# A change to a kernel

A Trainium2 kernel in Tile for eight cores. Each change is traced through the code before it is run; then its result is given, and at the end why.

## The inputs

From the reference program:

~~~python
D_MODEL = 1024
BATCH = 1
SEQ = 256
DEPTH = 2
CHUNK = 64
PLE_DIM = 256
N_MIXERS = 2
N_LAYERS_A = (DEPTH + 1) // 2
N_LAYERS_B = DEPTH // 2
EPS = 1e-6
GMLP_BLOCK = 128
GMLP_DIM = 2 * D_MODEL
GMLP_GROUPS = 8
GMLP_GROUP_DIM = GMLP_DIM // GMLP_GROUPS
MLSTM_INNER = 2 * D_MODEL
MLSTM_HEADS = 8
MLSTM_HEAD_DIM = MLSTM_INNER // MLSTM_HEADS
MLSTM_CONV = 4
QKV_BLOCK = 4
QKV_NBLK = MLSTM_INNER // QKV_BLOCK
D_FF = 2816
N_EXPERTS = 8
TOP_K = 2
kernel_name = 'hybrid_gmlp_mlstm_moe_streaming'
~~~

The reference program's inputs, by name, type and shape, before any split over the cores:

~~~text
x: bfloat16 [1, 256, 1024]
p: bfloat16 [2, 1, 256, 256]
norm_mix: bfloat16 [2, 1024]
norm_ffn: bfloat16 [2, 1024]
norm_ple: bfloat16 [2, 1024]
norm_final: bfloat16 [1024]
ga_w_in: bfloat16 [1, 1024, 4096]
ga_ln_g: bfloat16 [1, 2048]
ga_ln_b: bfloat16 [1, 2048]
ga_w_s: bfloat16 [1, 8, 128, 128]
ga_b_s: bfloat16 [1, 8, 128]
ga_w_out: bfloat16 [1, 2048, 1024]
mb_w_in: bfloat16 [1, 1024, 4096]
mb_conv_w: bfloat16 [1, 4, 2048]
mb_conv_b: bfloat16 [1, 2048]
mb_wq: bfloat16 [1, 512, 4, 4]
mb_wk: bfloat16 [1, 512, 4, 4]
mb_wv: bfloat16 [1, 512, 4, 4]
mb_w_gate: bfloat16 [1, 6144, 16]
mb_b_gate: bfloat16 [1, 16]
mb_norm_g: bfloat16 [1, 2048]
mb_skip: bfloat16 [1, 2048]
mb_w_out: bfloat16 [1, 2048, 1024]
fd_w_gate: bfloat16 [1, 1024, 2816]
fd_w_up: bfloat16 [1, 1024, 2816]
fd_w_down: bfloat16 [1, 2816, 1024]
fe_router: bfloat16 [1, 1024, 8]
fe_w_gate: bfloat16 [1, 8, 1024, 2816]
fe_w_up: bfloat16 [1, 8, 1024, 2816]
fe_w_down: bfloat16 [1, 8, 2816, 1024]
ple_w_proj: bfloat16 [2, 256, 1024]
ple_w_gate: bfloat16 [2, 1024, 1024]
~~~

## The kernel

This version passes the check below. Parts that the changes do not touch are left out, as marked.

~~~python
import concourse.bass as bass
from concourse import mybir
C8 = ("core_a", "core_b", "hbm")
GROUPS = [list(range(8))]
BF = mybir.dt.bfloat16
F32 = mybir.dt.float32
I32 = mybir.dt.int32
ALU = mybir.AluOpType
ACT = mybir.ActivationFunctionType
AX = mybir.AxisListType
EPS = 1e-6
CAP = 128
CAP1 = 100
PBYTES = 46 * 1024
REGIONS = {
    "a": "x_tok h_tok x_oc vg uT ctb vh gT gt1 lbf bsf onf rsw lbr bsr ws wT aT sg0 sg1 vst vsr t1_0 t1_1",
    "b": "zc zt sxT xcT qT kT va xmT gpart grecv zer tri Mr W PT hn oT o1 gs sgx",
    "c": "x5g e5 embg x6g th6 s6 hs y esg0 esg1 eat0 eat1 xgf htb hb hrt sel selw swT rtf x5t x6 iota lgr ext osel osw oyb oat osg oswT",
}
def input_shard_spec():
    return {
        "norm_ffn": (None, C8),
# ... lines 23 to 47 left out
def kernel(tc, ins, outs):
    nc = tc.nc
    V, A, P, T, S = nc.vector, nc.scalar, nc.gpsimd, nc.tensor, nc.sync
    out = outs[0]
    from contextlib import ExitStack
    with ExitStack() as st:
# ... lines 54 to 57 left out
        def ps(shape, dt=F32):
            return pp.tile(shape, dt, name="ps", tag="ps")
        slots, cursor = {}, {"p": 0, "a": 0, "b": 0, "c": 0}
        region = {n: r for r, names in REGIONS.items() for n in names.split()}
        def sbt(shape, dt, name, tag=None):
            size = 2 if dt == BF else 4
            for d in shape[1:]:
                size *= d
            size = (size + 31) // 32 * 32
            key = tag or name
            if key not in slots:
                r = region.get(key, "p")
                slots[key] = (cursor[r] + (0 if r == "p" else PBYTES), size)
                cursor[r] += size
                assert r != "p" or cursor[r] <= PBYTES, cursor
            off, cap = slots[key]
            assert size <= cap, name
            return sb.tile(shape, dt, name=name, offset=off)
        def wtile(shape, off, name):
            return wp.tile(shape, BF, name=name, offset=off)
        pend = []
        def load(o, i):
            d = S.dma_start(out=o, in_=i)
            for g in pend:
                tc.add_manual_dep(
                    d.ins, g.ins.name,
                    mybir.DependencyInfo(mybir.DependencyClass.Sync, mybir.DependencyReason.DATA), reason="pace")
            return d
        def gate(inst):
            pend.clear()
            pend.append(inst)
# ... lines 89 to 118 left out
        def preload(func):
            A.activation(out=warm[:], in_=epst[:], func=func)
        def busy_pe(n):
            wps = ps([128, 512])
            for _ in range(n):
                T.matmul(wps[:], lhsT=ones[:], rhs=wsrc[:], start=True, stop=True)
        preload(ACT.Sqrt)
        busy_pe(5)
        ws = sbt([128, 128], BF, "ws")
        P.dma_start(out=ws[:], in_=ins["ga_w_s"][0, 0])
# ... lines 129 to 162 left out
        def load_fd():
            load(fdg[:], ins["fd_w_gate"][0].rearrange("(c p) f -> p c f", p=128))
            load(fdu[:], ins["fd_w_up"][0].rearrange("(c p) f -> p c f", p=128))
        def load_fdd():
            load(fdd[:, 0:2, :], ins["fd_w_down"][0, 0:256, :].rearrange("(c p) f -> p c f", p=128))
        pw, pj = [], []
        p_tok = sbt([128, 2, 2, 256], BF, "p_tok")
        def load_ple(l):
            off = (41984, 47104)[l]
            pw.append(wtile([128, 8, 128], off, f"pw{l}"))
            pj.append(wtile([128, 2, 128], off + 2048, f"pj{l}"))
            if l == 0:
                load(p_tok[:], ins["p"].rearrange("l o (b t) f -> t (l o b) f", b=2).rearrange("t (l b) f -> t l b f", l=2))
            load(pj[l][:], ins["ple_w_proj"][l].rearrange("(c p) f -> p c f", p=128))
            load(pw[l][:], ins["ple_w_gate"][l].rearrange("(c p) f -> p c f", p=128))
# ... lines 178 to 180 left out
        def load_mlstm():
            wgv = ins["mb_w_gate"][0].rearrange("(k r) g -> k r g", k=3)
            for k in range(3):
                load(wgt[:, k], wgv[k, bass.ds(pid * 256, 256), :].rearrange("(c p) g -> p c g", p=128))
            mv = ins["mb_w_in"][0].rearrange("(c p) f -> p c f", p=128)
            for xz in range(2):
                load(min_[:, :, xz, :], mv[:, :, bass.ds(pid * 256 + xz * 2048, 256)])
            load(mout[:], ins["mb_w_out"][0].rearrange("(c p) f -> p c f", p=128))
        NCH, NA = 11, 7
# ... lines 190 to 213 left out
        def rsqrt(o, i, scale=1.0, bias=None):
            A.activation(out=o, in_=i, func=ACT.Sqrt, scale=scale, bias=epst[:] if bias is None else bias)
            V.reciprocal(o, o)
        na = sbt([128, 2], F32, "na")
        nb = sbt([128, 2], F32, "nb")
        def newton_rsqrt(y, v):
            V.tensor_scalar(out=y.bitcast(I32), in0=v.bitcast(I32), scalar1=-0.5, scalar2=1597463007.0, op0=ALU.mult, op1=ALU.add)
            for src, dst, c in ((y, nb[:], -3.0), (nb[:], y, -12.0)):
                for b in range(2):
                    V.scalar_tensor_tensor(out=na[:, b:b + 1], in0=src[:, b:b + 1], scalar=src[:, b:b + 1], in1=v[:, b:b + 1],
                                           op0=ALU.mult, op1=ALU.mult)
                V.scalar_tensor_tensor(out=dst, in0=na[:], scalar=c, in1=src, op0=ALU.add, op1=ALU.mult)
        HB = [slice(0, 128), slice(128, 256)]
        class Norm:
            def __init__(self, gcol, name, smul=1.0, early=None, busy=2):
                self.gcol, self.smul, self.early, self.busy = gcol, smul, early, busy
                self.xg = sbt([128, 256], BF, "xg")
                self.sq = sbt([128, 256], BF, "sq")
                self.sp = sbt([128, 2], F32, "sp")
                self.x = sbt([128, 256], F32, name, tag="x" + str(int(name[1]) % 2))
                self.hr = sbt([128, 8, 256], BF, "hr", tag="hT2" if int(name[1]) % 2 else "hT")
                self.sr = sbt([128, 8, 2], F32, "sr")
                self.outs = [self.hr, self.sr]
                self.nsem = 3
            def half(self, cc, sems, b, xr):
                h = HB[b]
                V.tensor_scalar(out=self.xg[:, h], in0=xr[b][:], scalar1=self.gcol, scalar2=None, op0=ALU.mult)
                A.activation(out=self.sq[:, h], in_=xr[b][:], func=ACT.Square)
                cc.remote_dma_broadcast_einops(self.hr[:, :, h], self.xg[:, h], remote_sem=sems[b], repeat="R p t -> S p R t")
            def finish(self, cc, sems, xr, fill):
# ... lines 244 to 253 left out
                cc.wait_inc(sems[0], 16, acquire=[self.hr[:, :, HB[0]]])
                busy_pe(self.busy)
                if self.early:
                    self.early(self.hr)
# ... lines 258 to 260 left out
        def project(w, a, x, nxt, fill=None, fill2=None, busy=3, after=None, extra=None, begun=None):
# ... lines 262 to 264 left out
            def begin():
                for b in range(2):
                    xr.append(ps([128, 128]))
                    T.matmul(xr[b][:], lhsT=identf[:], rhs=x[:, HB[b]], start=True, stop=False)
            n = len(w)
            nm = 2 if extra is None else 4
            def products(po, q, ab, first):
                for m in range(nm):
                    for k in range(n):
                        T.matmul(po[:, m], lhsT=w[k][:, (nm * q + m) * 128:(nm * q + m + 1) * 128], rhs=ab[k],
                                 start=k == 0 and first, stop=k == n - 1 and (first or m == nm - 1))
            if extra is None:
                begin()
            with tc.collective(replica_groups=GROUPS, shared_outs=[recv[:]] + [o[:] for o in nxt.outs], sems=2 + nxt.nsem) as cc:
# ... lines 279 to 297 left out
                if extra is not None:
                    begin()
                busy_pe(busy)
                if fill:
                    fill()
# ... lines 303 to 307 left out
                for b in range(2):
# ... lines 309 to 311 left out
                    if b == 0:
                        busy_pe(1)
                return nxt.finish(cc, cc.sems[2:], xr, fill2)
        def rstd_of(sr, act=None):
            v = sbt([128, 2], F32, "rv")
            V.tensor_reduce(out=v[:], in_=sr[:].rearrange("p r b -> p b r"), axis=AX.X, op=ALU.add)
            r = sbt([128, 2], F32, "rstd")
            if act is None:
                newton_rsqrt(r[:], v[:])
            else:
                A.activation(out=r[:], in_=v[:], func=ACT.Sqrt)
                preload(act)
                V.reciprocal(r[:], r[:])
            return r
        def row_of(r, eng=None):
            r_ps = ps([128, 256])
            for b in range(2):
                T.matmul(r_ps[:, b * 128:(b + 1) * 128], lhsT=r[:, b:b + 1].broadcast_to([128, 128]), rhs=identf[:], start=True, stop=True)
            row = sbt([128, 256], F32, "row")
            if eng is None:
                A.activation(out=row[:], in_=r_ps[:], func=ACT.Copy)
            else:
                V.tensor_copy(row[:], r_ps[:])
            return row
# ... lines 336 to 354 left out
        T.transpose(w_ps[:], ws[:], ident[:])
        busy_pe(3)
        V.reciprocal(rs0[:], rs0[:])
        preload(ACT.Gelu)
# ... lines 359 to 413 left out
        for ct in range(2):
            for k in range(8):
                T.matmul(u_ps[ct][:], lhsT=gin[:, k, 0, ct * 128:(ct + 1) * 128], rhs=hT[:, k, :], start=k == 0, stop=k == 7)
        for ct in range(2):
# ... lines 418 to 420 left out
        def col(i):
            return pb[:, i:i + 1]
# ... lines 423 to 426 left out
        for b in range(2):
            T.transpose(xo_ps[:, b * 128:(b + 1) * 128], x_oc[:, b], ident[:])
        busy_pe(4)
        vh = sbt([128, 2, 256], BF, "vh")
        for b in range(2):
            V.bn_aggr(out=mv2[:, b], in_=vsr[:, :, b, :])
        V.tensor_scalar(out=vrv[:], in0=mv2[:, :, 1], scalar1=EPS, scalar2=256.0, op0=ALU.add, op1=ALU.mult)
        V.tensor_tensor(out=uT[:, 0], in0=u_ps[0][:], in1=row0[:], op=ALU.mult)
# ... lines 435 to 448 left out
        for b in range(2):
# ... lines 450 to 454 left out
            V.tensor_tensor(out=gT[:, :, HB[b]], in0=gt1[:, b], in1=uT[:, :, HB[b]], op=ALU.mult)
        busy_pe(2)
        def bdm(i, ct):
            return bd[:, i, ct].rearrange("p n j -> p (n j)")
# ... lines 459 to 461 left out
        def dg_prep():
            for j in range(4):
                for ct in range(2):
                    V.tensor_scalar(out=dg[:, j, ct], in0=ident[:], scalar1=col(CW + 2 * j + ct), scalar2=None, op0=ALU.mult)
        def gate_prep():
            for i in range(3):
                t_ps = ps([128, 2, 128], BF)
                for ct in range(2):
                    T.transpose(t_ps[:, ct], bdm(i, ct), ident[:])
                A.activation(out=bdT[:, 2 * i:2 * i + 2], in_=t_ps[:], func=ACT.Copy)
        def gate_mul():
            G_ps = ps([128, 2, 2, 16])
            for ct in range(2):
                T.matmul(G_ps[:, 0, ct], lhsT=bdT[:, 0 + ct], rhs=wgt[:, 0, ct], start=True, stop=False)
                T.matmul(G_ps[:, 0, ct], lhsT=bdT[:, 2 + ct], rhs=wgt[:, 1, ct], start=False, stop=True)
                T.matmul(G_ps[:, 1, ct], lhsT=bdT[:, 4 + ct], rhs=wgt[:, 2, ct], start=True, stop=True)
            A.activation(out=Gw[:], in_=G_ps[:], func=ACT.Copy)
# ... lines 479 to 482 left out
        FT = [(0, 128), (128, 128), (256, 96)]
        gps = {}
        ple_ps = [[], []]
        def ple_mm(l, hr, b):
            g_ps = ps([128, 128])
            ple_ps[l].append(g_ps)
            for k in range(8):
                T.matmul(g_ps[:], lhsT=hr[:, k, HB[b]], rhs=pw[l][:, k], start=k == 0, stop=k == 7)
        def ffn_early(hr):
            for i in range(2):
                gps[i, 0] = ps([128, 256])
                for k in range(8):
                    T.matmul(gps[i, 0][:, HB[0]], lhsT=(fdg, fdu)[i][:, k, 0:128], rhs=hr[:, k, HB[0]], start=k == 0, stop=k == 7)
# ... lines 496 to 498 left out
        gate(w)
        P.tensor_scalar(out=hng[:], in0=pb[:, NG:NG + 2], scalar1=0.5, scalar2=None, op0=ALU.mult)
        P.tensor_scalar(out=hsk[:], in0=pb[:, SK:SK + 2], scalar1=0.5, scalar2=None, op0=ALU.mult)
        P.memset(xmT[:, :, 0:4], 0.0)
        P.memset(va[:, :, 256:257], 1.0)
        load_ple(0)
        load_fdd()
        load_mlstm()
        hr, sr, x1 = n1.hr, n1.sr, n1.x
        FT = [(0, 128), (128, 128), (256, 96)]
        aT = sbt([128, 3, 256], BF, "aT")
        emb = []
        pT = sbt([128, 2, 2, 256], BF, "pT")
        def emb_t(l):
            for c in range(2):
                pt2 = ps([128, 2, 128], BF)
                for b in range(2):
                    T.transpose(pt2[:, b], p_tok[:, l, b, c * 128:(c + 1) * 128], ident[:])
                A.activation(out=pT[:, l, c].rearrange("p (b t) -> p b t", b=2), in_=pt2[:], func=ACT.Copy)
        def emb_e(l):
            e_ps = ps([128, 2, 128])
            for b in range(2):
                for k in range(2):
                    T.matmul(e_ps[:, b], lhsT=pT[:, l, k, b * 128:(b + 1) * 128], rhs=pj[l][:, k], start=k == 0, stop=k == 1)
            e = sbt([128, 2, 128], F32, f"emb{l}")
            A.activation(out=e[:], in_=e_ps[:], func=ACT.Copy, scale=0.5)
            emb.append(e)
        def ffn_mm(i, m, h):
            f0, fn = FT[m]
            if (i, m) not in gps:
                gps[i, m] = ps([128, 256])
            for k in range(8):
                T.matmul(gps[i, m][0:fn, h], lhsT=(fdg, fdu)[i][:, k, f0:f0 + fn], rhs=hr[:, k, h], start=k == 0, stop=k == 7)
        sgs = {}
        def ffn_gate(m):
            fn = FT[m][1]
            t1 = sbt([128, 256], F32, f"t1_{m}", tag=("t1_0", "t1_1", "gt1")[m])
            V.tensor_tensor(out=t1[0:fn], in0=gps[0, m][0:fn], in1=row[0:fn], op=ALU.mult)
            sg = sgs[m] = sbt([128, 256], F32, f"sg{m}", tag=("sg0", "sg1", "vg")[m])
            A.activation(out=sg[0:fn], in_=t1[0:fn], func=ACT.Silu)
        def ffn_rows(m):
            fn = FT[m][1]
            V.tensor_tensor(out=sgs[m][0:fn], in0=sgs[m][0:fn], in1=row[0:fn], op=ALU.mult)
        def ffn_out(m, h=slice(0, 256)):
            fn = FT[m][1]
            V.tensor_tensor(out=aT[0:fn, m, h], in0=sgs[m][0:fn, h], in1=gps[1, m][0:fn, h], op=ALU.mult)
        ffn_mm(0, 0, HB[1])
        row = row_of(rstd_of(sr, ACT.Silu))
        ffn_mm(1, 0, HB[1])
        ALLT = slice(0, 256)
        ffn_mm(0, 1, ALLT)
        ffn_mm(0, 2, ALLT)
        ffn_mm(1, 1, ALLT)
        ffn_mm(1, 2, ALLT)
        ffn_gate(0)
        ffn_gate(1)
        ffn_rows(0)
        ffn_out(0)
        ffn_rows(1)
        ffn_gate(2)
        ffn_rows(2)
        ffn_out(1)
        for b in range(2):
            ffn_out(2, HB[b])
        emb_t(0)
        n2 = Norm(col(NP), "x2", 1024.0, early=lambda hr: ple_mm(0, hr, 0))
        w = project([fdd[0:fn, m] for m, (f0, fn) in enumerate(FT)],
                    lambda b: [aT[0:fn, m, HB[b]] for m, (f0, fn) in enumerate(FT)], x1, n2, lambda: (emb_e(0), gate_prep(), dg_prep()), gate_mul, 1, lambda: load_piece(1))
        gate(w)
        load_piece(4)
        hr, sr, x2 = n2.hr, n2.sr, n2.x
        def ple(l, hr, sr, dt, use, e):
            ple_mm(l, hr, 1)
            g_ps = ple_ps[l]
            busy_pe(3)
            r = rstd_of(sr)
            th = sbt([128, 2, 128], F32, "th")
            t2 = sbt([128, 2, 128], dt, f"t2_{l}")
            for b in range(2):
                A.activation(out=th[:, b], in_=g_ps[b][:], func=ACT.Tanh, scale=r[:, b:b + 1])
            if l == 0:
                preload(ACT.Sqrt)
            for b in range(2):
                V.scalar_tensor_tensor(out=t2[:, b], in0=th[:, b], scalar=1.0, in1=e[:, b], op0=ALU.add, op1=ALU.mult)
                if l:
                    use(b, th, t2[:, b])
            if l == 0:
                for b in range(2):
                    use(b, t2[:, b])
                busy_pe(4)
            return th
        m_pss = []
        def lstm_early(hr):
            for ct in range(2):
                m_pss.append(ps([128, 256]))
                m_part(hr, ct, 0)
        def m_part(hr, ct, b):
            for k in range(8):
                T.matmul(m_pss[ct][:, HB[b]], lhsT=min_[:, k, 0, ct * 128:(ct + 1) * 128], rhs=hr[:, k, HB[b]], start=k == 0, stop=k == 7)
        n3 = Norm(col(NM1), "x3", early=lstm_early)
        x_ps = [ps([128, 128]) for _ in range(2)]
        with tc.collective(replica_groups=GROUPS, shared_outs=[o[:] for o in n3.outs], sems=3) as cc:
            for b in range(2):
                T.matmul(x_ps[b][:], lhsT=identf[:], rhs=x2[:, HB[b]], start=True, stop=False)
            def use3(b, t2):
                T.matmul(x_ps[b][:], lhsT=t2, rhs=ident[:], start=False, stop=True)
                n3.half(cc, cc.sems, b, x_ps)
            ple(0, hr, sr, BF, use3, emb[0])
            w = n3.finish(cc, cc.sems, x_ps, None)
        gate(w)
        load_piece(7)
        hr, sr, x3 = n3.hr, n3.sr, n3.x
        m_part(hr, 0, 1)
        row = row_of(rstd_of(sr, ACT.Silu), V)
        m_part(hr, 1, 1)
        for ct in range(2):
            V.tensor_tensor(out=xmT[:, ct, 4:260], in0=m_pss[ct][:], in1=row[:], op=ALU.mult)
        z_pss = [ps([128, 256]) for _ in range(2)]
        def z_proj(ct, ks=range(8)):
            for k in ks:
                T.matmul(z_pss[ct][:], lhsT=min_[:, k, 1, ct * 128:(ct + 1) * 128], rhs=hr[:, k, :], start=k == 0, stop=k == 7)
        zt = sbt([128, 2, 256], F32, "zt")
        xcT = sbt([128, 2, 256], BF, "xcT")
        for ct in range(2):
            c_ps = ps([128, 256])
            for j in range(4):
                T.matmul(c_ps[:], lhsT=dg[:, j, ct], rhs=xmT[:, ct, 1 + j:257 + j], start=j == 0, stop=j == 3)
            A.activation(out=xcT[:, ct], in_=c_ps[:], func=ACT.Silu, bias=col(CB + ct))
        preload(ACT.Softplus)
        ga_ps = ps([128, 2, 16])
        for b in range(2):
            T.matmul(ga_ps[:, b], lhsT=ones[0:1, :], rhs=b8[:], start=b == 0, stop=False)
        for b in range(2):
            for ct in range(2):
                T.matmul(ga_ps[:, b], lhsT=xmT[:, ct, 4 + b * 128:4 + (b + 1) * 128], rhs=Gw[:, 1, ct], start=False, stop=False)
        zer = sbt([128, 256], F32, "zer")
        P.memset(zer[:], 0.0)
        tri = sbt([128, 128], F32, "tri")
        P.affine_select(out=tri[:], in_=onesf[:], pattern=[[1, 128]], compare_op=ALU.is_ge, fill=0.0, base=0,
                        channel_multiplier=-1)
        vv = []
        for j in range(2):
            v_ps = ps([128, 256])
            vv.append(v_ps)
            for ct in range(2):
                T.matmul(v_ps[:, ct * 128:(ct + 1) * 128], lhsT=xmT[:, ct, 4 + j * 128:4 + (j + 1) * 128], rhs=bdm(2, ct),
                         start=True, stop=True)
        for ct in range(2):
            for b in range(2):
                T.matmul(ga_ps[:, b], lhsT=xcT[:, ct, HB[b]], rhs=Gw[:, 0, ct], start=False, stop=ct == 1 and b == 1)
        gpart = sbt([128, 8, 4], F32, "gpart")
        w = V.tensor_copy(gpart[:].rearrange("p s (g b) -> p b g s", b=2), ga_ps[:].rearrange("p b (g s) -> p b g s", s=8))
        grecv = sbt([128, 8, 4], F32, "grecv")
        with tc.collective(replica_groups=GROUPS, shared_outs=[grecv[:]], sems=1) as cc:
            inc = cc.remote_dma_broadcast_einops(grecv[:], gpart[:], remote_sem=cc.sems[0], rearrange="R p S t -> S p R t")
            cc.wait_inc(cc.sems[0], inc, acquire=[grecv[:]])
        gate(w)
        load_piece(13)
        sxT = sbt([128, 2, 256], F32, "sxT")
        for ct in range(2):
            P.tensor_scalar(out=sxT[:, ct], in0=xcT[:, ct], scalar1=hsk[:, ct:ct + 1], scalar2=None, op0=ALU.mult)
        qT = sbt([128, 2, 256], BF, "qT")
        kT = sbt([128, 2, 256], BF, "kT")
        kps = []
        for ct in range(2):
            q_ps = ps([128, 2, 256])
            T.matmul(q_ps[:, 0], lhsT=bq[:, ct], rhs=xcT[:, ct], start=True, stop=True)
            T.matmul(q_ps[:, 1], lhsT=bdm(1, ct), rhs=xcT[:, ct], start=True, stop=True)
            A.activation(out=qT[:, ct], in_=q_ps[:, 0], func=ACT.Copy)
            kps.append(q_ps)
        z_proj(0)
        gsum = sbt([128, 4], F32, "gsum")
        V.tensor_reduce(out=gsum[:], in_=grecv[:].rearrange("p r t -> p t r"), axis=AX.X, op=ALU.add)
        for ct in range(2):
            V.tensor_copy(kT[:, ct], kps[ct][:, 1])
        for j in range(2):
            V.tensor_copy(va[:, j, 0:256], vv[j][:])
        fcol = sbt([128, 2], F32, "fcol")
        A.activation(out=fcol[:], in_=gsum[:, 2:4], func=ACT.Softplus, scale=-1.0)
        preload(ACT.Exp)
        zc = sbt([128, 1, 256], F32, "zc")
        A.activation(out=zc[:, 0], in_=z_pss[0][:], func=ACT.Copy)
        P.tensor_tensor(out=zt[:, 0], in0=zc[:, 0], in1=row[:], op=ALU.mult)
        ar_ps = ps([128, 256])
        for k, (h, c, m) in enumerate(((0, gsum[:, 0:1], identf), (1, gsum[:, 1:2], identf), (0, fcol[:, 0:1], tri),
                                       (1, fcol[:, 0:1], onesf), (1, fcol[:, 1:2], tri))):
            T.matmul(ar_ps[:, HB[h]], lhsT=c.broadcast_to([128, 128]), rhs=m[:], start=k == 0, stop=k == 4)
        bc_ps = ps([128, 2])
        for k, (h, m, c) in enumerate(((0, tri, fcol[:, 0:1]), (1, onesf, fcol[:, 0:1]), (1, tri, fcol[:, 1:2]))):
            T.matmul(bc_ps[:, h:h + 1], lhsT=m[:], rhs=c, start=k == 0, stop=k == 2)
        sT = [ps([128, 256]) for _ in range(2)]
        for j in range(2):
            for ct in range(2):
                T.matmul(sT[j][:, j * 128:], lhsT=kT[:, ct, j * 128:(j + 1) * 128], rhs=qT[:, ct, j * 128:], start=ct == 0, stop=ct == 1)
        z_proj(1, range(4))
        Mr = sbt([128, 256], F32, "Mr")
        V.tensor_tensor_scan(out=Mr[:], data0=ar_ps[:], data1=zer[:], initial=0.0, op0=ALU.max, op1=ALU.max)
        acol = sbt([128, 4], F32, "acol")
        bcol = sbt([128, 2], F32, "bcol")
        V.tensor_tensor(out=acol[:, 0:2], in0=bc_ps[:], in1=gsum[:, 0:2], op=ALU.add)
        V.tensor_copy(bcol[:], bc_ps[:])
        z_proj(1, range(4, 8))
        busy_pe(2)
        PT = sbt([128, 2, 256], BF, "PT")
        W = sbt([128, 2, 256], F32, "W")
        for j in range(2):
            V.tensor_tensor(out=W[:, j, j * 128:], in0=cmask[:, 0:256 - j * 128], in1=Mr[:, j * 128:], op=ALU.subtract)
            A.activation(out=W[:, j, j * 128:], in_=W[:, j, j * 128:], func=ACT.Exp, bias=acol[:, j:j + 1])
        for j in range(2):
            V.tensor_tensor(out=PT[:, j, j * 128:], in0=sT[j][:, j * 128:], in1=W[:, j, j * 128:], op=ALU.mult)
        V.tensor_tensor(out=zt[:, 1], in0=z_pss[1][:], in1=row[:], op=ALU.mult)
        mc_ps = ps([128, 2])
        for j in range(2):
            T.matmul(mc_ps[:, j:j + 1], lhsT=Mr[0:1, HB[j]], rhs=onesf[0:1, 0:1], start=True, stop=True)
        for ct in range(2):
            A.activation(out=zt[:, ct], in_=zt[:, ct], func=ACT.Tanh, scale=0.5)
        for j in range(2):
            A.activation(out=acol[:, 2 + j:3 + j], in_=mc_ps[:, j:j + 1], func=ACT.Exp, scale=-1.0, bias=bcol[:, j:j + 1])
        preload(ACT.Sqrt)
        gs = sbt([128, 2, 256], F32, "gs")
        for ct in range(2):
            P.tensor_scalar(out=gs[:, ct], in0=zt[:, ct], scalar1=hng[:, ct:ct + 1], scalar2=hng[:, ct:ct + 1], op0=ALU.mult, op1=ALU.add)
        sgx = sbt([128, 2, 256], BF, "sgx")
        def skip_term(ct):
            V.scalar_tensor_tensor(out=sgx[:, ct], in0=zt[:, ct], scalar=1.0, in1=sxT[:, ct], op0=ALU.add, op1=ALU.mult)
        skip_term(0)
        skip_term(1)
        qn_ps = ps([128, 2])
        n_ps = [ps([128, 256]) for _ in range(2)]
        for i in range(2):
            for j in range(i + 1):
                T.matmul(n_ps[i][:], lhsT=PT[:, j, HB[i]], rhs=va[:, j, 0:256], start=j == 0, stop=j == i)
            for j in range(i + 1):
                T.matmul(qn_ps[:, i:i + 1], lhsT=PT[:, j, HB[i]], rhs=va[:, j, 256:257], start=j == 0, stop=j == i)
        mpo = [ps([128, 2, 128]) for _ in range(4)]
        for q in range(4):
            for m in range(2):
                for ct in range(2):
                    T.matmul(mpo[q][:, m], lhsT=mout[:, ct, (2 * q + m) * 128:(2 * q + m + 1) * 128], rhs=sgx[:, ct, HB[0]],
                             start=ct == 0 and m == 0, stop=False)
        busy_pe(5)
        hn = sbt([128, 2, 256], BF, "hn")
        nst = sbt([128, 2, 6], F32, "nst")
        nmv = sbt([128, 2, 2], F32, "nmv")
        den = sbt([128, 2], F32, "den")
        for i in range(2):
            V.bn_stats(out=nst[:, i], in_=n_ps[i][:])
        V.scalar_tensor_tensor(out=den[:], in0=qn_ps[:], scalar=-1.0, in1=acol[:, 2:4], op0=ALU.mult, op1=ALU.max)
        V.bn_aggr(out=nmv[:, 0], in_=nst[:, 0])
        V.tensor_tensor(out=den[:], in0=den[:], in1=qn_ps[:], op=ALU.max)
        V.bn_aggr(out=nmv[:, 1], in_=nst[:, 1])
        V.scalar_tensor_tensor(out=den[:], in0=den[:], scalar=EPS, in1=den[:], op0=ALU.mult, op1=ALU.mult)
        V.tensor_tensor(out=den[:], in0=den[:], in1=nmv[:, :, 1], op=ALU.add)
        A.activation(out=den[:], in_=den[:], func=ACT.Sqrt)
        V.reciprocal(den[:], den[:])
        oT = sbt([128, 2, 256], BF, "oT")
        o1 = sbt([128, 2, 128], F32, "o1")
        nmd = sbt([128, 1], F32, "nmd")
        V.scalar_tensor_tensor(out=nmd[:], in0=nmv[:, 1, 0:1], scalar=-1.0, in1=den[:, 1:2], op0=ALU.mult, op1=ALU.mult)
        V.tensor_scalar(out=hn[:, 0], in0=n_ps[0][:], scalar1=nmv[:, 0, 0:1], scalar2=den[:, 0:1], op0=ALU.subtract, op1=ALU.mult)
        A.activation(out=hn[:, 1], in_=n_ps[1][:], func=ACT.Identity, scale=den[:, 1:2], bias=nmd[:])
        for i in range(2):
            hT_ps = ps([128, 2, 128], BF)
            for ct in range(2):
                T.transpose(hT_ps[:, ct], hn[:, i, ct * 128:(ct + 1) * 128], ident[:])
            if i == 0:
                V.tensor_tensor(out=oT[:, :, HB[i]], in0=hT_ps[:], in1=gs[:, :, HB[i]], op=ALU.mult)
            else:
                V.tensor_tensor(out=o1[:], in0=hT_ps[:], in1=gs[:, :, HB[i]], op=ALU.mult)
                V.tensor_tensor(out=oT[:, :, HB[i]], in0=o1[:], in1=sgx[:, :, HB[i]], op=ALU.add)
        triu = sbt([128, 128], BF, "triu")
        P.affine_select(out=triu[:], in_=ones[:], pattern=[[1, 128]], compare_op=ALU.is_gt, fill=0.0, base=0,
                        channel_multiplier=-1)
        ext = sbt([128, 8, 256], BF, "ext")
        P.memset(ext[:], 0.0)
        iota = sbt([128, CAP], F32, "iota")
        P.iota(iota[:], pattern=[[1, CAP]], base=0, channel_multiplier=0, allow_small_or_imprecise_dtypes=True)
        rtf = sbt([128, 8], F32, "rtf")
        P.tensor_copy(rtf[:], rtb[:])
        x4 = sbt([128, 256], F32, "x4", tag="x0")
        hrt = sbt([128, 8, 2, 128], BF, "hrt")
        lgr = sbt([128, 8, 18], F32, "lgr")
        gfb = sbt([128, 128], F32, "gfb")
        class Route:
            outs, nsem = [lgr, hrt], 3
            def __init__(self):
                self.xgf = sbt([128, 256], F32, "xgf")
                self.hb = sbt([128, 256], BF, "hb")
                self.sq = sbt([128, 256], BF, "sq")
                self.htb = sbt([128, 2, 128], BF, "htb")
                self.lgp = sbt([128, 18], F32, "lgp")
            def half(self, cc, sems, b, xr):
                h = HB[b]
                A.activation(out=self.xgf[:, h], in_=xr[b][:], func=ACT.Copy, scale=col(NF + 1))
                A.activation(out=self.sq[:, h], in_=xr[b][:], func=ACT.Square)
                V.tensor_scalar(out=self.hb[:, h], in0=xr[b][:], scalar1=col(NF + 1), scalar2=None, op0=ALU.mult)
            def finish(self, cc, sems, xr, fill):
                ht_ps = [ps([128, 128], BF) for _ in range(2)]
                lg_ps = ps([128, 9, 2])
                for b in range(2):
                    T.matmul(lg_ps[:, 0:8, b], lhsT=self.xgf[:, HB[b]], rhs=rtf[:], start=True, stop=True)
                for b in range(2):
                    T.matmul(lg_ps[:, 8:9, b], lhsT=self.sq[:, HB[b]], rhs=ones[:, 0:1], start=True, stop=True)
                w = V.tensor_copy(self.lgp[:].rearrange("p (e b) -> p e b", b=2), lg_ps[:])
                cc.remote_dma_broadcast_einops(lgr[:], self.lgp[:], remote_sem=sems[0], repeat="R p f -> S p R f")
                for b in range(2):
                    T.transpose(ht_ps[b][:], self.hb[:, HB[b]], ident[:])
                    V.tensor_copy(self.htb[:, b], ht_ps[b][:])
                cc.remote_dma_broadcast_einops(hrt[:], self.htb[:], remote_sem=sems[1], repeat="R p b f -> S p R b f")
                for b in range(2):
                    A.activation(out=x4[:, HB[b]], in_=xr[b][:], func=ACT.Copy)
                emb_t(1)
                gf_ps = ps([128, 128])
                T.matmul(gf_ps[:], lhsT=ones[0:1, :], rhs=gfr[:], start=True, stop=True)
                V.tensor_copy(gfb[:], gf_ps[:])
                busy_pe(4)
                cc.wait_inc(sems[0], 16, acquire=[lgr[:]])
                cc.wait_inc(sems[1], 16, acquire=[hrt[:]])
                return w
        w = project([mout[:, 0], mout[:, 1]], lambda b: [oT[:, ct, HB[b]] for ct in range(2)], x3, Route(),
                    after=lambda: load_piece(3), begun=mpo)
        gate(w)
        load_piece(100)
        ls = sbt([128, 9, 2], F32, "ls")
        V.tensor_reduce(out=ls[:].rearrange("p e b -> p (e b)"), in_=lgr[:].rearrange("p r f -> p f r"), axis=AX.X, op=ALU.add)
        top = sbt([128, 2, 8], F32, "top")
        r4 = sbt([128, 2], F32, "rstd")
        A.activation(out=r4[:], in_=ls[:, 8], func=ACT.Sqrt, scale=1.0 / 1024, bias=epst[:])
        preload(ACT.Silu)
        lo8 = sbt([128, 8, 2], F32, "lo8")
        V.tensor_tensor(out=lo8[:], in0=ls[:, 0:8, :], in1=oh[:].unsqueeze(2).broadcast_to([128, 8, 2]), op=ALU.mult)
        lo = sbt([128, 2], F32, "lo")
        for b in range(2):
            V.max(out=top[:, b], in_=ls[:, 0:8, b])
        V.tensor_reduce(out=lo[:], in_=lo8[:].rearrange("p e b -> p b e"), axis=AX.X, op=ALU.add)
        mkf = sbt([128, 2], F32, "mkf")
        mk = sbt([128, 2], BF, "mk")
        V.tensor_tensor(out=mk[:], in0=lo[:], in1=top[:, :, 1], op=ALU.is_ge)
        V.tensor_tensor(out=mkf[:], in0=lo[:], in1=top[:, :, 1], op=ALU.is_ge)
        mkr = sbt([128, 2], F32, "mkr")
        V.reciprocal(r4[:], r4[:])
        V.tensor_tensor(out=mkr[:], in0=mkf[:], in1=r4[:], op=ALU.mult)
        rk_ps = ps([128, 2])
        cn_ps = ps([128, 1])
        T.matmul(rk_ps[:, 0:1], lhsT=triu[:], rhs=mk[:, 0:1], start=True, stop=True)
        T.matmul(rk_ps[:, 1:2], lhsT=triu[:], rhs=mk[:, 1:2], start=True, stop=False)
        T.matmul(rk_ps[:, 1:2], lhsT=ones[:], rhs=mk[:, 0:1], start=False, stop=True)
        rk = sbt([128, 2], F32, "rk")
        for b in range(2):
            T.matmul(cn_ps[:], lhsT=ones[:], rhs=mk[:, b:b + 1], start=b == 0, stop=b == 1)
        busy_pe(2)
        V.tensor_copy(rk[:], rk_ps[:])
        cni = sbt([128, 1], I32, "cni")
        V.tensor_copy(cni[:], cn_ps[:])
        selb = sbt([128, 2, CAP], BF, "sel")
        for b in range(2):
            V.tensor_scalar(out=selb[:, b], in0=iota[:], scalar1=rk[:, b:b + 1], scalar2=mkr[:, b:b + 1], op0=ALU.is_equal, op1=ALU.mult)
        hs = sbt([128, 8, CAP], BF, "hs")
        gus = [ps([128, 4, CAP]) for _ in range(2)]
        for q in range(4):
            hs_ps = ps([128, 2, CAP])
            for c in range(2):
                for b in range(2):
                    T.matmul(hs_ps[:, c], lhsT=hrt[:, q * 2 + c, b], rhs=selb[:, b], start=b == 0, stop=b == 1)
            if q % 2:
                A.activation(out=hs[:, q * 2:q * 2 + 2], in_=hs_ps[:], func=ACT.Copy)
            else:
                V.tensor_copy(hs[:, q * 2:q * 2 + 2], hs_ps[:])
        tt = sbt([128, 2], F32, "tt")
        def combine():
            V.tensor_tensor(out=tt[:], in0=top[:, :, 0], in1=top[:, :, 1], op=ALU.add)
            V.scalar_tensor_tensor(out=tt[:], in0=lo[:], scalar=2.0, in1=tt[:], op0=ALU.mult, op1=ALU.subtract)
            V.tensor_tensor(out=tt[:], in0=tt[:], in1=r4[:], op=ALU.mult)
            A.activation(out=tt[:], in_=tt[:], func=ACT.Tanh, scale=0.5)
            V.tensor_scalar(out=tt[:], in0=tt[:], scalar1=0.5, scalar2=0.5, op0=ALU.mult, op1=ALU.add)
            V.tensor_tensor(out=tt[:], in0=tt[:], in1=mkf[:], op=ALU.mult)
        def overflow():
            combine()
            ork = sbt([128, 2], F32, "ork")
            osel = sbt([128, 2, CAP], BF, "osel")
            osw = sbt([128, 2, CAP], BF, "osw")
            oswT = sbt([CAP, 2, 128], BF, "oswT")
            ohs = sbt([128, 8, CAP], BF, "ohs", tag="send")
            V.tensor_scalar(out=ork[:], in0=rk[:], scalar1=-float(CAP), scalar2=None, op0=ALU.add)
            oa, ob = ps([128, 512]), ps([128, 512])
            o_ps = oa[:, 0:256].rearrange("p (b t) -> p b t", b=2)
            for b in range(2):
                V.tensor_scalar(out=osel[:, b], in0=iota[:], scalar1=ork[:, b:b + 1], scalar2=mkr[:, b:b + 1], op0=ALU.is_equal, op1=ALU.mult)
                V.tensor_scalar(out=osw[:, b], in0=iota[:], scalar1=ork[:, b:b + 1], scalar2=tt[:, b:b + 1], op0=ALU.is_equal, op1=ALU.mult)
                T.matmul(o_ps[:, b], lhsT=osw[:, b], rhs=ident[:], start=True, stop=True)
            V.tensor_copy(oswT[:], o_ps)
            for q in range(2):
                g_ps = ob[:].rearrange("p (c n) -> p c n", c=4)
                for c in range(4):
                    for b in range(2):
                        T.matmul(g_ps[:, c], lhsT=hrt[:, q * 4 + c, b], rhs=osel[:, b], start=b == 0, stop=b == 1)
                V.tensor_copy(ohs[:, q * 4:q * 4 + 4], g_ps)
            oy = sbt([CAP, 1024], F32, "oy", tag="hT")
            V.memset(oy[:], 0.0)
            ow = sbt([128, 2, 8, 128], BF, "ow", tag="recv")
            od = sbt([128, 1024], BF, "od", tag="xd")
            with tc.For_i(0, 22) as i:
                S.dma_start(out=ow[:, 0], in_=eg_v[:, :, bass.ds(i * 128, 128)])
                S.dma_start(out=ow[:, 1], in_=eu_v[:, :, bass.ds(i * 128, 128)])
                S.dma_start(out=od[:], in_=ins["fe_w_down"][0, 0][bass.ds(i * 128, 128), :])
                o2 = oa[:, 0:256].rearrange("p (u n) -> p u n", u=2)
                for u in range(2):
                    for k in range(8):
                        T.matmul(o2[:, u], lhsT=ow[:, u, k], rhs=ohs[:, k], start=k == 0, stop=k == 7)
                osg = sbt([128, CAP], F32, "osg")
                A.activation(out=osg[:], in_=o2[:, 0], func=ACT.Silu)
                oat = sbt([128, CAP], BF, "oat")
                V.tensor_tensor(out=oat[:], in0=osg[:], in1=o2[:, 1], op=ALU.mult)
                for q in range(2):
                    o_y = ob
                    T.matmul(o_y[:], lhsT=oat[:], rhs=od[:, q * 512:(q + 1) * 512], start=True, stop=True)
                    V.tensor_tensor(out=oy[:, q * 512:(q + 1) * 512], in0=oy[:, q * 512:(q + 1) * 512], in1=o_y[:], op=ALU.add)
            oyb = sbt([CAP, 1024], BF, "oyb")
            V.tensor_copy(oyb[:], oy[:])
            for m in range(8):
                e_ps = (oa, ob)[m % 2][:, 0:256].rearrange("p (b t) -> p b t", b=2)
                T.matmul(e_ps, lhsT=oyb[:, m * 128:(m + 1) * 128], rhs=oswT[:], start=True, stop=True)
                V.tensor_copy(ext[:, m].rearrange("p (b t) -> p b t", b=2), e_ps)
        y_ps = [ps([CAP, 256]) for _ in range(4)]
        ats = []
        def up(j, n):
            for i in range(2):
                for m in range(2):
                    for k in range(8):
                        T.matmul(gus[j % 2][:, i * 2 + m, 0:n], lhsT=chunks[j][i][:, k, m * 128:(m + 1) * 128], rhs=hs[:, k, 0:n],
                                 start=k == 0, stop=k == 7)
        def act(j):
            gu = gus[j % 2]
            sg = sbt([128, 2, CAP], F32, f"esg{j % 2}")
            A.activation(out=sg[:], in_=gu[:, 0:2], func=ACT.Silu)
            at = sbt([128, 2, CAP], BF, f"eat{j % 2}")
            V.tensor_tensor(out=at[:], in0=sg[:], in1=gu[:, 2:4], op=ALU.mult)
            ats.append(at)
        def down(j):
            for hh in range(4):
                for m in range(2):
                    T.matmul(y_ps[hh][:], lhsT=ats[j][:, m], rhs=chunks[j][2][m][:, hh * 256:(hh + 1) * 256],
                             start=j == 0 and m == 0, stop=j == NCH - 1 and m == 1)
        up(0, CAP)
        count = nc.values_load(cni[0:1, 0:1], min_val=0, max_val=256)
        act(0)
        up(1, CAP)
        with tc.If(count > CAP):
            overflow()
        down(0)
        act(1)
        selw = sbt([128, 2, CAP], BF, "selw")
        swT = sbt([CAP, 256], BF, "swT")
        for j in range(2, NCH):
            with tc.If(count > CAP1) as many:
# ... lines 954 to 976 left out
        def emb_last():
            emb_e(1)
            P.tensor_tensor(out=embg[:], in0=emb[1][:], in1=gfb[:].unsqueeze(1).broadcast_to([128, 2, 128]), op=ALU.mult)
# ... lines 980 to 982 left out
        def turn5():
            x5_ps = ps([128, 2, 128])
            for b in range(2):
                T.matmul(x5_ps[:, b], lhsT=n5.x[:, HB[b]], rhs=identf[:], start=True, stop=True)
            A.activation(out=x5t[:], in_=x5_ps[:], func=ACT.Copy)
            P.tensor_tensor(out=x5g[:], in0=x5t[:], in1=gfb[:].unsqueeze(1).broadcast_to([128, 2, 128]), op=ALU.mult)
# ... lines 989 to 997 left out
            def use6(b, th, t2):
                V.scalar_tensor_tensor(out=x6[:, b], in0=th[:, b], scalar=1.0, in1=emb[1][:, b], op0=ALU.add, op1=ALU.mult)
                V.tensor_tensor(out=x6g[:, b], in0=x5g[:, b], in1=t2, op=ALU.add)
                cc.remote_dma_broadcast_einops(yr[:, :, b], x6g[:, b], remote_sem=cc.sems[b], repeat="R p f -> S p R f")
                V.tensor_tensor(out=x6[:, b], in0=x5t[:, b], in1=x6[:, b], op=ALU.add)
# ... lines 1003 to 1011 left out
        V.tensor_reduce(out=v6[:], in_=s6r[:].rearrange("p r b -> p b r"), axis=AX.X, op=ALU.add)
# ... lines 1013 to 1020 left out
~~~

## The check

Each version is built for the chip and then run in the instruction-level simulator with its race detector on. The run must end, and the outputs must be finite and agree with the reference within bounds. A version can fail by a data race, a semaphore race, a deadlock, NaN or inf, wrong values, a read of memory that it has not written, or a refusal by the build. The simulator fills memory that was never written with NaN and refuses most reads of bytes that still belong to an earlier tile. Tile gives a tile its slot at its first write; tiles of one tag take their slots in the order in which the code first writes them, while other ready work may be reordered; a deadlock over slots is found when the kernel is built.

## Change 1, to the kernel above

~~~diff
--- before.py
+++ after.py
@@ -696,9 +696,7 @@
         acol = sbt([128, 4], F32, "acol")
         bcol = sbt([128, 2], F32, "bcol")
         V.tensor_tensor(out=acol[:, 0:2], in0=bc_ps[:], in1=gsum[:, 0:2], op=ALU.add)
-        V.tensor_copy(bcol[:], bc_ps[:])
         z_proj(1, range(4, 8))
-        busy_pe(2)
         PT = sbt([128, 2, 256], BF, "PT")
         W = sbt([128, 2, 256], F32, "W")
         for j in range(2):
@@ -707,6 +705,7 @@
         for j in range(2):
             V.tensor_tensor(out=PT[:, j, j * 128:], in0=sT[j][:, j * 128:], in1=W[:, j, j * 128:], op=ALU.mult)
         V.tensor_tensor(out=zt[:, 1], in0=z_pss[1][:], in1=row[:], op=ALU.mult)
+        V.tensor_copy(bcol[:], bc_ps[:])
         mc_ps = ps([128, 2])
         for j in range(2):
             T.matmul(mc_ps[:, j:j + 1], lhsT=Mr[0:1, HB[j]], rhs=onesf[0:1, 0:1], start=True, stop=True)
@@ -722,7 +721,6 @@
         def skip_term(ct):
             V.scalar_tensor_tensor(out=sgx[:, ct], in0=zt[:, ct], scalar=1.0, in1=sxT[:, ct], op0=ALU.add, op1=ALU.mult)
         skip_term(0)
-        skip_term(1)
         qn_ps = ps([128, 2])
         n_ps = [ps([128, 256]) for _ in range(2)]
         for i in range(2):
@@ -731,11 +729,12 @@
             for j in range(i + 1):
                 T.matmul(qn_ps[:, i:i + 1], lhsT=PT[:, j, HB[i]], rhs=va[:, j, 256:257], start=j == 0, stop=j == i)
         mpo = [ps([128, 2, 128]) for _ in range(4)]
-        for q in range(4):
-            for m in range(2):
-                for ct in range(2):
+        def mpo_part(ct):
+            for q in range(4):
+                for m in range(2):
                     T.matmul(mpo[q][:, m], lhsT=mout[:, ct, (2 * q + m) * 128:(2 * q + m + 1) * 128], rhs=sgx[:, ct, HB[0]],
                              start=ct == 0 and m == 0, stop=False)
+        mpo_part(0)
         busy_pe(5)
         hn = sbt([128, 2, 256], BF, "hn")
         nst = sbt([128, 2, 6], F32, "nst")
@@ -750,6 +749,8 @@
         V.scalar_tensor_tensor(out=den[:], in0=den[:], scalar=EPS, in1=den[:], op0=ALU.mult, op1=ALU.mult)
         V.tensor_tensor(out=den[:], in0=den[:], in1=nmv[:, :, 1], op=ALU.add)
         A.activation(out=den[:], in_=den[:], func=ACT.Sqrt)
+        skip_term(1)
+        mpo_part(1)
         V.reciprocal(den[:], den[:])
         oT = sbt([128, 2, 256], BF, "oT")
         o1 = sbt([128, 2, 128], F32, "o1")
~~~

### Trace

1. The hunks, in order.
 - Hunk 1: `V.tensor_copy(bcol[:], bc_ps[:])` leaves its place, and `busy_pe(2)` (one `ps` tile, two matmuls) is removed.
 - Hunk 2: the `bcol` copy returns after the `zt[:, 1]` product and before `mc_ps`.
 - Hunk 3: `skip_term(1)` (writes `sgx[:, 1]`, reads `zt[:, 1]`, `sxT[:, 1]`) leaves its early place.
 - Hunk 4: the `mpo` loops become `mpo_part(ct)`, with only `mpo_part(0)` called there; banks `mpo[0..3]`.
 - Hunk 5: `skip_term(1)` and `mpo_part(1)` come after the `Sqrt` on `den`.

2. Moved copy: is `bcol` written before its first read? Its only printed reader is `A.activation(out=acol[:, 2 + j:3 + j], ..., bias=bcol[:, j:j + 1])`, which follows the `mc_ps` matmuls in the text. The copy stands above them. Both forms move [128, 2] from PSUM to SBUF on VectorE, which is legal. `acol[:, 0:2]` still comes from the `tensor_tensor` on `bc_ps`, unmoved.

3. Does `bc_ps` still hold its values? Its three matmuls write columns 0, 1, 1 with `start` only at k=0; nothing later writes that tile. Its last access is now the moved copy, so its release moves there, and another tile cannot get the slot first.

4. Does the longer hold close a slot cycle? First writes run `ar_ps`, `bc_ps`, `sT[0]`, `sT[1]`, `z_pss[1]`, then `mc_ps`. The pool's depth is in an omitted line; PSUM has eight banks. At `z_pss[1]`, at most five of these are live. Formerly the `wps` of `busy_pe(2)` came next; now `mc_ps` does. VectorE before the copy needs `ar_ps`, `bc_ps`, `sT`, `z_pss[1]`, and ScalarE's `Exp` on `W`. None needs `mc_ps`, so the copy never waits on a tile that waits for its bank. By `mc_ps`, the only live tiles among these could be those five, making six.

5. Removed `busy_pe(2)`: does any wait leave with it? Its `wps` has no reader and feeds nothing; `ones` and `wsrc` are only read. No wait of another instruction rests on it.

6. `mpo` accumulation by hand. Old order for q=0: (m0,ct0,start), (m0,ct1), (m1,ct0), (m1,ct1). New `mpo_part(0)`: m0 with `start=True` clears the bank's bits and overwrites columns 0–127; m1 with `start=False` finds clear bits in columns 128–255 and overwrites. The PSUM page of the Trainium skill states this overwrite where the bit is clear. For q=1 to q=3 the same happens in other banks. `mpo_part(1)`: `start` is `ct == 0 and m == 0`, False for both m, so all eight matmuls add. Each column ends with ct0 + ct1, as before.

7. Does anything clear those bits between the parts? `busy_pe(5)` starts on its own `wps`, in another bank while `mpo` is live. The live set is `n_ps[0]`, `qn_ps`, `n_ps[1]`, `mpo[0..3]`, `wps`: eight, the same as before. No `ps` tile is requested before `mpo_part(1)`, and `hT_ps` comes later, when `wps` has no remaining use. `mpo` is continued through `begun=mpo` in `project`, whose lines are partly omitted; it is called after both parts.

8. Is `sgx[:, 1]` written before each read? Readers are `mpo_part(1)` (`sgx[:, 1, HB[0]]`) and the i=1 `oT` add. `skip_term(1)` precedes both. `mpo_part(0)` reads only ct=0, written by `skip_term(0)`. `zt[:, 1]` was put through `Tanh` well earlier, and no printed line rewrites `zt` or `sxT` in between.

9. New neighbours on VectorE: `skip_term(1)` sits before `V.reciprocal(den[:], den[:])`, with no shared bytes. It depends on ScalarE and GpSimd work issued earlier, not on `den`. `mpo_part(1)` on TensorE waits for `skip_term(1)`, whose VectorE predecessors need `n_ps` and `qn_ps`, both already issued on TensorE. No cycle.

10. Regions "b" and "c" both begin at `PBYTES`, so does the later read of `zt` and `sxT` meet a new owner? `P.memset(ext[:], 0.0)` can overlay `zt`, and `hrt` or `lgr` may overlay `sxT`. Those writes come after `skip_term(1)` in the text, so their slots wait for its release. GpSimd's `gs` products precede `ext`, hence the wait on VectorE cannot turn back on itself. No `sbt` call changed order, so all offsets stand.

11. Weighing: the riskiest new access is `mpo_part(1)` adding into banks left open by `mpo_part(0)`; `start=ct == 0 and m == 0` closes it, being False throughout the second part. No fault was found on the printed lines, so the forecast is a pass, with only the omitted `project` lines and pool depth unseen.

Verdict before the run: it passes the check (chance of passing: 93 in 100).

### Result

The version passed the check.

## Why change 1 passed

A near version read memory that it had not written, or went out of bounds:

~~~text
concourse.bass_interp.WorkerFailure: Worker process crashed during simulation: 1 (exit code 1), 2 (exit code 1), 3 (exit code 1), 4 (exit code 1), 5 (exit code 1), 6 (exit code 1), 7 (exit code 1), 8 (exit code 1)
Worker 1 raised RuntimeError: Attempt to read data for sbuf tensor sgx_1068 (id: 152) accessed memory that's potentially conflicting with
- gT_361 (line 75, id: 66)
(The other workers' errors are in this exception's `raised`, and on stderr.)
~~~

From that version to this one:

~~~diff
--- before.py
+++ after.py
@@ -730,11 +730,11 @@
                 T.matmul(qn_ps[:, i:i + 1], lhsT=PT[:, j, HB[i]], rhs=va[:, j, 256:257], start=j == 0, stop=j == i)
         mpo = [ps([128, 2, 128]) for _ in range(4)]
-        for ct in range(2):
+        def mpo_part(ct):
             for q in range(4):
                 for m in range(2):
                     T.matmul(mpo[q][:, m], lhsT=mout[:, ct, (2 * q + m) * 128:(2 * q + m + 1) * 128], rhs=sgx[:, ct, HB[0]],
                              start=ct == 0 and m == 0, stop=False)
-            if ct == 0:
-                busy_pe(5)
+        mpo_part(0)
+        busy_pe(5)
         hn = sbt([128, 2, 256], BF, "hn")
         nst = sbt([128, 2, 6], F32, "nst")
@@ -751,4 +751,5 @@
         A.activation(out=den[:], in_=den[:], func=ACT.Sqrt)
         skip_term(1)
+        mpo_part(1)
         V.reciprocal(den[:], den[:])
         oT = sbt([128, 2, 256], BF, "oT")
~~~

The place most easily broken is the read of `sgx[:, 1, HB[0]]`. Those bytes are filled only by `skip_term(1)`, now issued after the `Sqrt` on `den`. The version splits the loop: `mpo_part(0)` reads only `sgx[:, 0]`, already written by `skip_term(0)`, and `mpo_part(1)` stands directly after `skip_term(1)`.

The near version ran `for ct in range(2)` with both trips ahead of `skip_term(1)`, so its ct=1 matmuls read `sgx[:, 1]` before any write. Its message names that read: `sgx_1068` "accessed memory that's potentially conflicting with" `gT_361`. `gT` is in region "a" and `sgx` in region "b", and `sbt` starts both at `PBYTES`. The unwritten half still belonged to `gT`.

The deciding rule comes from the code's order and the check: a tile's bytes are its own only once written, and a dependency can follow only a write already issued.

The accumulation also survives the split: `start=ct == 0 and m == 0` is False throughout part 1, so all eight matmuls add. By the skill page on PSUM, in part 0 m=1 overwrites where m=0's start cleared the bits.

On a chip. No chip run of this version is shown, and a pass in the simulator leaves that open.

The trace in hindsight. Step 8 decided it: `sgx[:, 1]` is written by `skip_term(1)` before `mpo_part(1)` and before the i=1 add. Step 6 settles the sums.

Step 10 was incomplete: it weighs "b" against "c", yet region "a" starts at `PBYTES` as well, and the near version's conflict is with `gT`, in "a".

The counts hold: five earlier tiles plus `mc_ps` make six in step 4, and three plus four plus one make eight in step 7. Steps 4 and 7 rest on a pool depth left out; step 7 also on `project`. The pass settles both doubts for the build and the simulator.

To carry over. When a producer of one half of a tile is moved down, check that every reader of that half stands below it too; where a single start clears the bank, splitting the accumulation loop between its summed terms (here ct0 and ct1) must then keep that start in the first part.
